# A change to a kernel

A Trainium2 kernel in Tile for eight cores. Each change is traced through the code before it is run; then its result is given, and at the end why.

## The inputs

From the reference program:

~~~python
D_MODEL = 1024
BATCH = 1
SEQ = 256
DEPTH = 1
CHUNK = 64
Q_BLOCK = 128
HG_HEADS = 8
HG_DK = 128
HG_DV = D_MODEL // HG_HEADS
HG_KW = HG_HEADS * HG_DK
HG_VW = HG_HEADS * HG_DV
FOX_HEADS = 8
FOX_DH = 128
FOX_W = FOX_HEADS * FOX_DH
MEM_LEN = 256
MEM_HEADS = 4
MEM_DH = D_MODEL // MEM_HEADS
D_FF = 2816
N_BRANCH = 2
EPS = 1e-6
IN_SPLITS = [HG_KW, HG_KW, HG_VW, HG_VW, FOX_W, FOX_W, FOX_W, FOX_HEADS, N_BRANCH * D_MODEL]
IN_COLS = sum(IN_SPLITS)
IN_OFFSETS = list(np.cumsum(IN_SPLITS)[:-1])
kernel_name = "hgrn2_fox_macaron_sandwich_hybrid"
_drawn_inputs = setup_float32
def setup_float32(seed: int = 0) -> dict:
    key = jax.random.key(0)
    ks = iter(jax.random.split(key, 40))
    f32 = jnp.float32
    def w(shape, fan_in):
        return jax.random.normal(next(ks), shape, f32) * (fan_in ** -0.5)
    def gain(shape):
        return 1.0 + 0.05 * jax.random.normal(next(ks), shape, f32)
    L, D = DEPTH, D_MODEL
    return {
        "x": jax.random.normal(next(ks), (BATCH, SEQ, D), f32),
        "mem": jax.random.normal(next(ks), (BATCH, MEM_LEN, D), f32),
        "ffn1_pre_g": gain((L, D)),
        "ffn1_w_in": w((L, D, 2 * D_FF), D),
        "ffn1_w_down": w((L, D_FF, D), D_FF),
        "ffn1_post_g": gain((L, D)),
        "mix_pre_g": gain((L, D)),
        "w_in": w((L, D, IN_COLS), D),
        "hg_lb_logits": 0.5 * jax.random.normal(next(ks), (L + 1, HG_HEADS, HG_DK), f32),
        "hg_norm_g": gain((L, HG_VW)),
        "fox_f_bias": 1.0 + 0.5 * jax.random.normal(next(ks), (L, FOX_HEADS), f32),
        "w_branch_a": w((L, HG_VW, D), HG_VW),
        "w_branch_b": w((L, FOX_W, D), FOX_W),
        "b_gate": 0.02 * jax.random.normal(next(ks), (L, N_BRANCH * D), f32),
        "w_out": w((L, D, D), D),
        "mix_post_g": gain((L, D)),
        "mem_pre_g": gain((L, D)),
        "mem_kv_g": gain((L, D)),
        "w_mq": w((L, D, D), D),
        "w_mkv": w((L, D, 2 * D), D),
        "w_mo": w((L, D, D), D),
        "mem_post_g": gain((L, D)),
        "ffn2_pre_g": gain((L, D)),
        "ffn2_w_in": w((L, D, 2 * D_FF), D),
        "ffn2_w_down": w((L, D_FF, D), D_FF),
        "ffn2_post_g": gain((L, D)),
    }
def setup_float32(seed=0):
    import zlib
    import numpy as np
    out = dict(_drawn_inputs(seed))
    spreads = {}
    factors = {'b_gate': 8.0, 'ffn2_pre_g': 2.951, 'ffn2_post_g': 4.199}
    for name, (base, spread) in spreads.items():
        noise = np.random.default_rng([zlib.crc32(name.encode()), seed]).standard_normal(out[name].shape)
        drawn = base * np.exp(spread * noise) if base else spread * noise
        out[name] = __import__('jax').numpy.asarray(drawn.astype(out[name].dtype))
    for name, factor in factors.items():
        out[name] = (out[name] * factor).astype(out[name].dtype)
    return out
def setup_inputs():
    return {k: jnp.asarray(v).astype(jnp.bfloat16) for k, v in setup_float32(0).items()}
~~~

## The kernel

This version passes the check below. Parts that the changes do not touch are left out, as marked.

~~~python
from concourse import mybir, bass
AF = mybir.ActivationFunctionType
ALU = mybir.AluOpType
AX = mybir.AxisListType
ET = mybir.EngineType
F32 = mybir.dt.float32
BF = mybir.dt.bfloat16
I8 = mybir.dt.int8
G8 = [list(range(8))]
CORES = ("core_a", "core_b", "hbm")
EPS = 1e-6
NEG = -1.0e30
# ... lines 13 to 21 left out
def kernel(tc, ins, outs):
# ... lines 23 to 25 left out
    mm = nc.tensor.matmul
    act = nc.scalar.activation
    tt = nc.vector.tensor_tensor
    ts = nc.vector.tensor_scalar
    stt = nc.vector.scalar_tensor_tensor
    def own(n):
        return bass.ds(pid * n, n)
    with (
        tc.sbuf_pool(name="const", bufs=1) as cp,
        tc.sbuf_pool(name="wts", bufs=1) as wp,
        tc.sbuf_pool(name="work", bufs=1) as sp,
        tc.sbuf_pool(name="tmp", bufs=2) as tp,
        tc.psum_pool(name="pw", bufs=1) as pwp,
        tc.psum_pool(name="ps", bufs=7) as pp,
        tc.manual_schedule(engines={ET.PE, ET.Activation, ET.DVE, ET.Pool, ET.SP}),
    ):
        zer = cp.tile([128, 256], BF, name="zer")
        nc.vector.memset(zer[:], 0.0)
        warm_ps = pwp.tile([128, 512], F32, name="warm_ps")
        def warm(n):
            for _ in range(n):
                mm(warm_ps[:, 0:256], zer[:, 0:128], zer[:], start=True, stop=True)
        def psum(name):
            return pp.tile([128, 512], F32, name=name, tag="bank")
        def psum_b(name):
            return pp.tile([128, 1024], BF, name=name, tag="bank")
        def wt(name, shape, dt=F32, tag=None):
            return sp.tile(shape, dt, name=name, tag=tag or "t_" + name)
# ... lines 54 to 59 left out
        for kb in range(8):
            nc.sync.dma_start(out=w1[:, kb], in_=w1_src[kb, :, :, own(352)])
        m_in = [wt(f"m_in{t}", [128, 1024], BF) for t in range(2)]
        for t in range(2):
            nc.sync.dma_start(out=m_in[t][:], in_=ins["mem"][0, t * 128:(t + 1) * 128, :])
# ... lines 65 to 70 left out
        ident = cp.tile([128, 128], BF, name="ident")
        nc.vector.memset(ident[:], 1.0)
        nc.gpsimd.affine_select(out=ident[:], in_=ident[:], compare_op=ALU.is_equal, fill=0.0, base=0,
                                pattern=[[-1, 128]], channel_multiplier=1)
        g_pre = cp.tile([8, 128], BF, name="g_pre")
        nc.gpsimd.dma_start(out=g_pre[:], in_=ins["ffn1_pre_g"][0, :].rearrange("(b c) -> b c", c=128))
        gr = cp.tile([80, 128], BF, name="gr")
# ... lines 78 to 80 left out
        epst = cp.tile([128, 1], F32, name="epst")
        nc.vector.memset(epst[:], EPS)
        ones = cp.tile([128, 128], BF, name="ones")
        nc.vector.memset(ones[:], 1.0)
        ones_f = cp.tile([128, 256], F32, name="ones_f")
        nc.vector.memset(ones_f[:], 1.0)
        keep = [cp.tile([128, 256], I8, name=f"keep{i}") for i in range(2)]
        causal = cp.tile([128, 128], BF, name="causal")
        identf = cp.tile([128, 128], F32, name="identf")
        for i in range(2):
            nc.vector.memset(keep[i][:], 1.0)
        nc.vector.memset(causal[:], 0.0)
        for i in range(2):
            nc.gpsimd.affine_select(out=keep[i][:], in_=keep[i][:], compare_op=ALU.is_ge, fill=0.0, base=-128 * i,
                                    pattern=[[1, 256]], channel_multiplier=-1)
        nc.gpsimd.affine_select(out=causal[:], in_=causal[:], compare_op=ALU.is_ge, fill=NEG, base=0,
                                pattern=[[-1, 128]], channel_multiplier=1)
        nc.gpsimd.tensor_copy(identf[:], ident[:])
        pick = cp.tile([128, 32], F32, name="pick")
        nc.gpsimd.tensor_copy(pick[:], ident[:, 0:32])
        for q in range(1, 4):
            nc.gpsimd.tensor_tensor(pick[:], pick[:], ident[:, 32 * q:32 * q + 32], ALU.add)
        side = cp.tile([128, 8], F32, name="side")
# ... lines 104 to 111 left out
        fb_row = cp.tile([128, 1], BF, name="fb_row")
        nc.vector.memset(fb_row[:], 0.0)
        nc.sync.dma_start(out=fb_row[0:1, :], in_=ins["fox_f_bias"][0:1, bass.ds(pid, 1)])
        w_in = ins["w_in"][0]
        wx_t = wp.tile([128, 8, 8, 128], BF, name="wx", tag="w16")
        wx = wx_t[:, 0:7]
        def load_x(*gs):
            for g in gs:
                nc.sync.dma_start(out=wx[:, g], in_=w_in[:, 1024 * g:1024 * g + 1024].rearrange("(kb p) c -> p kb c", p=128)[:, :, own(128)])
        load_x(1, 0)
        wf = cp.tile([128, 8, 1], BF, name="wf")
        wg = wp.tile([128, 8, 256], BF, name="wg")
        wkv = wp.tile([128, 8, 256], BF, name="wkv")
        nc.sync.dma_start(out=wkv[:], in_=ins["w_mkv"][0].rearrange("(kb p) c -> p kb c", p=128)[:, :, own(256)])
        is_v = cp.tile([128, 1], F32, name="is_v")
        nc.sync.dma_start(out=is_v[:], in_=side[:, bass.ds(pid, 1)])
        wba = wp.tile([128, 1024], BF, name="wba")
        wbb = wp.tile([128, 1024], BF, name="wbb")
        def gate(ap):
            nc.gpsimd.memset(ap, 0.0)
# ... lines 132 to 138 stand in the diff
            gate(w[0:1, ks[0], 0:1])
            src = ins[name][0].rearrange("(kb p) d -> p kb d", p=128)
            for i in ks:
# ... lines 142 to 149 stand in the diff
            return load_sq("w_out", "wo", None, range(0, 6))
        def loads_3():
            wmq = load_sq("w_mq", "wmq")
            wmo = load_sq("w_mo", "w16")
            w2 = wp.tile([128, 8, 2, 352], BF, name="w2", tag="w_ffn")
# ... lines 155 to 158 left out
        def xbuf(name, f, tag=None):
            return (wt("s_" + name, [128, 8, f], BF, tag=tag), wt("r_" + name, [128, 8, f], BF))
# ... lines 161 to 164 left out
        a2a_g = xbuf("g", 64)
# ... lines 166 to 174 left out
        recvs = [p[1] for p in a2a_f1 + a2a_b + [a2a_a, a2a_g]] + h1_r + h2_r + [kv_r, o_rt]
        with tc.collective(replica_groups=G8, shared_outs=[r[:] for r in recvs], sems=len(recvs) + 5) as cc:
# ... lines 177 to 181 left out
            def send_each(pair):
                src, dst = pair
                sem = cc.sems[next(sem_i)]
                inc = cc.remote_dma_broadcast_einops(dst[:], src[:], remote_sem=sem, rearrange="R P S F -> S P R F")
                return lambda: cc.wait_inc(sem, inc, acquire=[dst[:]])
            def rstd_of(ss, name, n):
                l = tp.tile([128, n], F32, name=name + "_l", tag=f"l{n}")
                r = tp.tile([128, n], F32, name=name + "_r", tag=f"r{n}", bufs=4)
# ... lines 190 to 201 stand in the diff
                pss = [psum_b("tr") for _ in range(4)]
                for t in range(2):
                    if t == 1:
                        mid()
                    for b in range(8):
                        j = b % 2
                        nc.tensor.transpose(pss[b // 2][:, j * 256 + t * 128:j * 256 + t * 128 + 128],
                                            xn[t][:, b * 128:(b + 1) * 128], ident[:])
                end()
                for b2 in range(4):
                    ps = pss[b2]
                    if b2 % 2 == 0:
                        tt(hT[:, 2 * b2:2 * b2 + 2, :], ps[:, 0:512].rearrange("p (b r) -> p b r", b=2),
                           gain[:, 2 * b2:2 * b2 + 2].unsqueeze(2).to_broadcast([128, 2, 256]), ALU.mult)
                    else:
                        for j in range(2):
                            b = 2 * b2 + j
                            act(hT[:, b, :], ps[:, j * 256:(j + 1) * 256], AF.Copy, scale=gain[:, b:b + 1])
                return hT
            def gcol(i):
                return gt[:, 8 * i:8 * i + 8]
            def bc(g, n=8):
                return g.unsqueeze(2).to_broadcast([128, n, 32])
            def v3(ap, n=8):
                return ap.rearrange("p (b r) -> p b r", b=n)
            def rowbc(r, n=8):
                return r.unsqueeze(1).to_broadcast([128, n, 32])
            def hs(h):
                return slice(128 * h, 128 * h + 128)
            class Junction:
                def __init__(self, name, gp, gn, eng):
                    self.name, self.gp, self.gn = name, gp, gn
                    self.gpn = cp.tile([128, 8], F32, name=name + "_gpn")
                    eng.tensor_tensor(self.gpn[:], gp, gn, ALU.mult)
                    gp2 = cp.tile([128, 8], F32, name=name + "_gp2")
                    eng.tensor_tensor(gp2[:], gp, gp, ALU.mult)
                    self.G2 = wt(name + "_G2", [128, 8, 128], BF, tag="t_G2")
                    eng.tensor_copy(self.G2[:], gp2[:].unsqueeze(2).to_broadcast([128, 8, 128]))
                def prepare(self, x, sx, eng):
# ... lines 241 to 243 left out
                    eng.tensor_tensor(v3(self.xg[:]), v3(x[:]), bc(self.gp), ALU.mult)
                    eng.tensor_tensor(v3(self.xgn[:]), v3(x[:]), bc(self.gn), ALU.mult)
                def run(self, y, dst, send, fill):
# ... lines 247 to 251 left out
                    sy, ss = psum(n + "_sy"), psum(n + "_ss")
                    for h in range(2):
                        act(sq[:, hs(h)], y[h], AF.Square)
                        tt(p1[:, hs(h)], y[h], self.xg[:, hs(h)], ALU.mult)
                    for b in range(8):
                        mm(sy[:, 0:32], ones[:], sq[:, b * 32:(b + 1) * 32], start=b == 0, stop=b == 7)
                    for b in range(8):
                        mm(ss[:, 0:32], self.G2[:, b, :], sq[:, b * 32:(b + 1) * 32], start=b == 0, stop=b == 7)
                    for b in range(8):
                        mm(ss[:, 32:64], ones[:], p1[:, b * 32:(b + 1) * 32], start=b == 0, stop=b == 7)
                    fill()
                    l = tp.tile([128, 32], F32, name=n + "_l", tag="j_l")
                    sv = tp.tile([128, 32], F32, name=n + "_sv", tag="j_sv")
                    r1 = tp.tile([128, 32], F32, name=n + "_r1", tag="j_r1")
                    v = tp.tile([128, 32], F32, name=n + "_v", tag="j_v")
                    u = tp.tile([128, 32], F32, name=n + "_u", tag="j_u")
                    act(l[:], sy[:, 0:32], AF.Ln, bias=epst[:], scale=1.0 / 1024)
                    act(sv[:], l[:], AF.Exp, scale=0.5)
                    ts(v[:], sy[:, 0:32], 1.0 / 1024, EPS, ALU.mult, ALU.add)
                    tt(v3(gyn[:, hs(0)], 4), v3(y[0], 4), bc(self.gpn[:, 0:4], 4), ALU.mult)
                    tt(v[:], v[:], self.sx[:], ALU.mult)
                    tt(v3(gyn[:, hs(1)], 4), v3(y[1], 4), bc(self.gpn[:, 4:8], 4), ALU.mult)
                    tt(v[:], v[:], ss[:, 0:32], ALU.add)
                    tt(u[:], ss[:, 32:64], sv[:], ALU.mult)
                    stt(u[:], u[:], 2.0, v[:], ALU.mult, ALU.add)
                    l2_ = tp.tile([128, 32], F32, name=n + "_l2", tag="j_l2")
                    r2 = tp.tile([128, 32], F32, name=n + "_r2", tag="j_r2")
                    act(l2_[:], u[:], AF.Ln, scale=1.0 / 1024)
                    act(r2[:], l2_[:], AF.Exp, scale=-0.5)
                    act(r1[:], l[:], AF.Exp, scale=-0.5)
                    m1 = wt("j_m1", [128, 128])
                    nc.gpsimd.tensor_tensor(v3(m1[:], 4), v3(self.xgn[:, hs(1)], 4), rowbc(sv[:], 4), ALU.mult)
                    nc.gpsimd.tensor_tensor(m1[:], m1[:], gyn[:, hs(1)], ALU.add)
                    tt(v3(self.xgn[:, hs(0)], 4), v3(self.xgn[:, hs(0)], 4), rowbc(sv[:], 4), ALU.mult)
                    tt(gyn[:, hs(0)], gyn[:, hs(0)], self.xgn[:, hs(0)], ALU.add)
                    tt(v3(dst[:, hs(0)], 4), v3(gyn[:, hs(0)], 4), rowbc(r2[:], 4), ALU.mult)
                    ret = [send(0)] if send else None
                    tt(v3(dst[:, hs(1)], 4), v3(m1[:], 4), rowbc(r2[:], 4), ALU.mult)
                    if send:
                        ret.append(send(1))
                    for h in range(2):
                        tt(v3(gy[:, hs(h)], 4), v3(y[h], 4), bc(self.gp[:, 4 * h:4 * h + 4], 4), ALU.mult)
                    def residual():
                        xn = tp.tile([128, 256], F32, name=n + "_x", tag="xres")
                        sx2 = wt(n + "_sx", [128, 32])
                        nc.gpsimd.tensor_tensor(v3(gy[:]), v3(gy[:]), rowbc(r1[:]), ALU.mult)
                        nc.gpsimd.tensor_tensor(xn[:], self.x[:], gy[:], ALU.add)
# ... lines 299 to 302 left out
            def ffn_up(rhs, w, name, waits):
                nj = [128, 128, 96]
                gu = [psum(f"{name}_gu{j}") for j in range(3)]
# ... lines 306 to 308 left out
                for i, ks in enumerate(halves):
                    if waits:
                        waits[i]()
                    for j in range(3):
                        for kb in ks:
                            for g in range(2):
                                mm(gu[j][0:nj[j], g * 256:(g + 1) * 256], w[:, kb, g, j * 128:j * 128 + nj[j]], rhs(kb),
                                   start=kb == 0 and g == 0, stop=kb == 7, skip_group_check=True)
                for j in range(3):
                    n = nj[j]
                    sl = tp.tile([128, 256], F32, name="sl", tag="sl")
                    act(sl[0:n], gu[j][0:n, 0:256], AF.Silu)
                    tt(ac[0:n, j, :], sl[0:n], gu[j][0:n, 256:512], ALU.mult)
                nc.scalar.preload_act_table_set(TAB_LN)
                return ac
            def ffn_down(ac, wd, pairs, name, mid=None):
                nj = [128, 128, 96]
                waits = []
                for h in range(2):
                    s, _ = pairs[h]
                    pss = [psum(f"{name}_d") for _ in range(2)]
                    for js in ((0, 1), (2,)) if h == 0 else ((0, 1, 2),):
                        for q in range(2):
                            for i in range(2):
                                b = 4 * h + 2 * q + i
                                for j in js:
                                    mm(pss[q][:, i * 256:(i + 1) * 256], wd[0:nj[j], j, b * 128:(b + 1) * 128],
                                       ac[0:nj[j], j, :], start=i == 0 and j == 0, stop=j == 2, skip_group_check=True)
                    for q in range(2):
# ... lines 338 to 341 left out
                        else:
                            nc.scalar.copy(o, i_)
                    waits.append(send_each(pairs[h]))
# ... lines 345 to 347 left out
            def ffn_reduce(waits, pairs, name, fill=lambda h: None):
                ys = []
                for h in range(2):
                    fill(h)
                    y = psum(f"{name}_y{h}")
                    waits[h]()
                    for src in range(8):
                        mm(y[:, 0:128], ident[:], pairs[h][1][:, src, :], start=src == 0, stop=src == 7)
                    ys.append(y[:, 0:128])
                return ys
            warm(12)
            gpre = cp.tile([128, 8], F32, name="gpre")
            gp_ps = psum_b("g_ps")
            def gains_pre():
                nc.tensor.transpose(gp_ps[:, 0:8], g_pre[:], ident[0:8, 0:8])
                nc.vector.tensor_copy(gpre[:], gp_ps[:, 0:8])
            hT = transp(x_in, gpre[:], "hT", gains_pre)
            scr = wt("x_scr", [128, 4, 1024], BF, tag="t_d_all")
# ... lines 366 to 372 stand in the diff
            gu = [psum(f"f1_gu{j}") for j in range(3)]
            ac = wt("f1_act", [128, 3, 256], BF, tag="act")
            rb_ps = psum("rb_ps")
            rb = wt("rb", [128, 256], tag="t_j_xgn")
            def up_mm(kb, j):
                for g in range(2):
                    mm(gu[j][0:nj[j], g * 256:(g + 1) * 256], w1[:, kb, g, j * 128:j * 128 + nj[j]], hT[:, kb, :],
                       start=kb == 0 and g == 0, stop=kb == 7, skip_group_check=True)
# ... lines 381 to 383 left out
            for j in range(3):
                for kb in range(4, 8):
                    up_mm(kb, j)
                if j == 0:
                    for t in range(2):
                        mm(rb_ps[:, 128 * t:128 * t + 128], ones_f[:, 0:128], dgx[:, t, :], start=True, stop=True)
                    nc.scalar.copy(rb[:], rb_ps[:, 0:256])
            for j in range(3):
                n = nj[j]
                sl = tp.tile([128, 256], F32, name="sl", tag="sl")
                ul = tp.tile([128, 256], F32, name="ul", tag="ul")
                tt(sl[0:n], gu[j][0:n, 0:256], rb[0:n], ALU.mult)
                act(sl[0:n], sl[0:n], AF.Silu)
                tt(ul[0:n], gu[j][0:n, 256:512], rb[0:n], ALU.mult)
                (nc.gpsimd if j < 1 else nc.vector).tensor_tensor(ac[0:n, j, :], sl[0:n], ul[0:n], ALU.mult)
            gt = cp.tile([128, 80], F32, name="gt")
            x0 = tp.tile([128, 256], F32, name="x0", tag="xres")
            def gains():
                ps_gt = psum_b("gt_ps")
                nc.tensor.transpose(ps_gt[:, 0:80], gr[:], ident[0:80, 0:80])
                ps_xo = psum_b("xo_ps")
                for b in range(8):
                    nc.tensor.transpose(ps_xo[:, b * 32:(b + 1) * 32], x_own[:, b * 128:(b + 1) * 128], ident[0:32, 0:32])
                nc.vector.tensor_copy(gt[:], ps_gt[:, 0:80])
                nc.vector.tensor_copy(x0[:], ps_xo[:, 0:256])
            memT = transp(m_in, gcol(4), "memT", lambda: None, gains)
            sq0 = wt("sq0", [128, 256], BF, tag="t_j_sq")
            act(sq0[:], x0[:], AF.Square)
            (g_f1post, g_mixpre, g_mixpost, g_mempre, g_memkv, g_mempost, g_f2pre, g_f2post) = [gcol(i) for i in range(8)]
            g_hg = gt[:, 64:65]
            nc.gpsimd.tensor_scalar(g_f1post, g_f1post, 0.5, None, ALU.mult)
# ... lines 415 to 428 stand in the diff
            ps = psum("sx0")
            for b in range(8):
# ... lines 431 to 446 stand in the diff
                    mm(k_ps[:, 256 * j:256 * j + 256], wkv[:, kb, 128 * j:128 * j + 128], memT[:, kb, :], start=kb == 0, stop=kb == 7)
            y = ffn_reduce(w_f1, a2a_f1, "f1", lambda h: mem_k(0, range(4 * h, 4 * h + 4)))
            rbm_ps = psum("rbm_ps")
            def mem_kv():
                for t in range(2):
                    mm(rbm_ps[:, 128 * t:128 * t + 128], ones_f[:, 0:128], dgm[:, t, :], start=True, stop=True)
                mem_k(1)
                for t in range(2):
                    for kb in range(8):
                        mm(v_ps[:, 256 * t:256 * t + 256], memT[:, kb, t * 128:(t + 1) * 128], wkv[:, kb, :],
# ... lines 457 to 464 stand in the diff
            kh = wt("kh", [128, 512], BF, tag="t_qk")
            tt(kh[:].rearrange("p (j m) -> p j m", j=2), k_ps[:].rearrange("p (j m) -> p j m", j=2),
# ... lines 467 to 485 stand in the diff
                for kb in ks:
                    mm(ps, w(kb), h1v[kb // 4][:, kb % 4], start=kb == 0, stop=kb == 7, skip_group_check=True)
            def sig_lanes(x, e, sg):
                act(e, x, AF.Exp, scale=-1.0)
                act(sg, e, AF.Ln, bias=1.0)
                act(sg, sg, AF.Exp, scale=-1.0)
            ps_f, ps_q, ps_c = psum("ps_f"), psum("ps_q"), psum("ps_c")
            for h in range(2):
                w_h1[h]()
                ks = range(4 * h, 4 * h + 4)
                proj(ps_f[:, 0:256], lambda kb: wx[:, 1, kb, :], ks)
# ... lines 497 to 509 stand in the diff
                for kb in range(8):
                    mm(ps_v[:, t * 256:t * 256 + 256], h1c[:, kb, 128 * t:128 * t + 128], wx[:, 2:7:4, kb, :],
                       start=kb == 0, stop=kb == 7)
            xf = wt("xf", [128, 256], tag="rows1")
            ts(xf[:], ps_f[:, 0:256], -43.0, None, ALU.max)
            e_f, l1, l2 = wt("e_f", [128, 256]), wt("l1", [128, 256]), wt("l2", [128, 256])
            act(e_f[:], xf[:], AF.Exp, scale=-1.0)
            act(l1[:], e_f[:], AF.Ln, bias=1.0)
            act(l2[:], e_f[:], AF.Ln, bias=1.0, scale=lbc)
            xq, s_q = wt("xq", [128, 256]), wt("s_q", [128, 256])
            ts(xq[:], ps_q[:, 0:256], -43.0, None, ALU.max)
            w_kv = send_all(kv_r, kv_s[:])
            b, bk = wt("b", [128, 256]), wt("bk", [128, 256])
            stt(bk[:], xf[:], nlo, l1[:], ALU.add, ALU.add)
# ... lines 524 to 533 stand in the diff
            b_mr = b_m.rearrange("p (c r) o -> p c r o", c=8)
            bk_c = bk[:].rearrange("p (c s) -> p c s", c=8)
            def kb_half(t, h):
                return t[:, 512 * h:512 * h + 512].rearrange("p (c r s) -> p c r s", c=4, r=4)
            lv = [(1280, 32), (1536, 64), (1792, 128)]
            def level(off, w, eng):
                n = 128 // w
                bv = b[:].rearrange("p (n h i) -> p n h i", n=n, h=2)
                bkv = bk[:].rearrange("p (n h i) -> p n h i", n=n, h=2)
                ref = bv[:, :, 0, w - 1:w].to_broadcast([128, n, w])
                eng.tensor_tensor(d_all[:, off + 128:off + 256].rearrange("p (n i) -> p n i", n=n), bv[:, :, 1, :], ref, ALU.subtract)
# ... lines 545 to 550 stand in the diff
               b[:].rearrange("p (n i) -> p n i", i=8), b_m.to_broadcast([128, 32, 8]), ALU.subtract)
            for h in range(2):
                tt(kb_half(d_all, h), b_mr[:, 4 * h:4 * h + 4].to_broadcast([128, 4, 4, 32]),
                   bk_c[:, 4 * h:4 * h + 4, :].unsqueeze(2).to_broadcast([128, 4, 4, 32]), ALU.subtract)
            level(*lv[2], nc.vector)
            act(e_all[:, 1024:1280], d_all[:, 1024:1280], AF.Exp)
            for h in range(2):
                act(e_all[:, 512 * h:512 * h + 512], d_all[:, 512 * h:512 * h + 512], AF.Exp)
# ... lines 559 to 575 stand in the diff
            vv = wt("vv", [128, 2, 2, 128], BF)
            nc.scalar.copy(vv[:].rearrange("p t c v -> p (t c v)"), ps_v[:])
            act(sg[:], sg[:], AF.Ln, bias=1.0)
            act(sg[:], sg[:], AF.Exp, scale=-1.0)
            ps_s = psum("ps_s")
            for i in (1, 0):
# ... lines 582 to 588 stand in the diff
            for c in range(8):
                i, p0 = c // 4, 32 * (c % 4)
                for r in range(4):
                    t0 = 32 * c + 8 * r
                    mm(ps_a[p0:p0 + 32, i * 256 + t0:i * 256 + t0 + 8],
                       e_all[:, (4 * c + r) * 32:(4 * c + r) * 32 + 32], e_all[:, 1024 + t0:1024 + t0 + 8],
                       start=True, stop=True, skip_group_check=True, tile_position=(0, p0))
            off = lv[0][0]
            for n in range(4):
                i, p0 = n // 2, 64 * (n % 2)
                t0 = 64 * n + 32
                mm(ps_a[p0:p0 + 32, i * 256 + t0:i * 256 + t0 + 32],
                   e_all[:, off + 32 * n:off + 32 * n + 32], e_all[:, off + 128 + 32 * n:off + 160 + 32 * n],
                   start=True, stop=True, skip_group_check=True, tile_position=(0, p0))
            off = lv[1][0]
            for n in range(2):
                mm(ps_a[0:64, 64:128] if n == 0 else ps_a[0:64, 256 + 192:512],
                   e_all[:, off + 64 * n:off + 64 * n + 64], e_all[:, off + 128 + 64 * n:off + 192 + 64 * n],
# ... lines 607 to 635 stand in the diff
            ps_t = psum("pt_ps")
            mm(ps_t[:, 128:256], pes[1][:, 0:128], ident[:], start=True, stop=True)
            mm(ps_t[:, 256:384], pes[1][:, 128:256], ident[:], start=True, stop=True)
            mm(ps_t[:, 0:128], pes[0][:, 0:128], ident[:], start=True, stop=True)
            pt = wt("pt", [128, 384], BF)
# ... lines 641 to 654 stand in the diff
                    ps = psum(name)
                    for i in range(2):
                        bl = 2 * q + i
                        mm(ps[:, i * 256:(i + 1) * 256], w[:, bl * 128:(bl + 1) * 128], o[:], start=True, stop=True)
                    o_ = s[q // 2][:, :, (q % 2) * 64:(q % 2) * 64 + 64].rearrange("p s (b r) -> p b s r", b=2)
                    i_ = ps[:].rearrange("p (b s r) -> p b s r", b=2, s=8)
                    if q % 2 == 0:
                        nc.vector.tensor_copy(o_, i_)
                    else:
# ... lines 664 to 697 stand in the diff
                w_b[h]()
                for src in range(8):
                    mm(ps_yb[h][:, 0:128], ident[:], a2a_b[h][1][:, src, :], start=src == 0, stop=src == 7)
            w_g()
            gr_ = a2a_g[1][:].rearrange("p (g q) (j r) -> p g (q j) r", g=2, j=2)
            nc.gpsimd.tensor_tensor(v3(ya[:, hs(1)], 4), v3(ya[:, hs(1)], 4), gr_[:, 0, 4:8], ALU.mult)
            tt(v3(ya[:, hs(0)], 4), v3(ya[:, hs(0)], 4), gr_[:, 0, 0:4], ALU.mult)
            for h in range(2):
                tt(v3(yb[:, hs(h)], 4), v3(ps_yb[h][:, 0:128], 4), gr_[:, 1, 4 * h:4 * h + 4], ALU.mult)
                tt(ym[:, hs(h)], ya[:, hs(h)], yb[:, hs(h)], ALU.add)
            def square_mm(w, r, name):
                pss = [psum(name + str(h)) for h in range(2)]
                for ks, bs in ((range(4), range(8)), (range(4, 8), range(4)), (range(4, 8), range(4, 8))):
                    for kb in ks:
                        for b_ in bs:
                            mm(pss[b_ // 4][:, (b_ % 4) * 32:(b_ % 4) * 32 + 32], w[:, kb, b_ * 128:(b_ + 1) * 128],
                               r[:, kb * 32:(kb + 1) * 32], start=kb == 0 and b_ % 4 == 0, stop=kb == 7, skip_group_check=True)
# ... lines 715 to 717 left out
            x2, _ = j2.run(z, hm, None, lambda: warm(10))
# ... lines 719 to 724 left out
            ts(qm[:, 128:256], z[1], 1.0 / 16, None, ALU.mult)
            w_kv()
            ps_m = psum("ps_m")
            for h in range(4):
                for k in range(2):
                    bl = 2 * h + k
                    mm(ps_m[32 * h:32 * h + 32, 0:256], qm[:, bl * 32:(bl + 1) * 32], kv_r[:, h, 256 * k:256 * k + 256],
                       start=k == 0, stop=k == 1, skip_group_check=True, tile_position=(0, 32 * h))
            st = wt("stm", [128, 3])
            nc.vector.tensor_reduce(st[:, 0:1], ps_m[:, 0:256], axis=AX.X, op=ALU.max, negate=True)
            pm = wt("pm", [128, 256], BF)
            act(pm[:], ps_m[:, 0:256], AF.Exp, bias=st[:, 0:1])
            ps = psum("pm_ps")
            for t in range(2):
                mm(ps[:, t * 128:(t + 1) * 128], pm[:, t * 128:(t + 1) * 128], ident[:], start=True, stop=True)
            pmt = wt("pmt", [128, 256], BF)
            nc.vector.tensor_copy(pmt[:], ps[:, 0:256])
            ps_ms = psum("ps_ms")
            for t in range(2):
                mm(ps_ms[:, 0:128], ones[:], pmt[:, t * 128:(t + 1) * 128], start=t == 0, stop=t == 1)
            rs = wt("rs", [128, 128])
            act(rs[:], ps_ms[:, 0:128], AF.Ln)
            act(rs[:], rs[:], AF.Exp, scale=-1.0)
            om = wt("om", [128, 256], BF)
            for hh in range(2):
                ps_mo = psum("ps_mo")
# ... lines 751 to 755 left out
                tt(om[:, hs(hh)].rearrange("p (h k r) -> p h k r", h=2, k=2),
                   ps_mo[:, 0:128].rearrange("p (h k r) -> p h k r", h=2, k=2),
                   rs[:, 64 * hh:64 * hh + 64].rearrange("p (h r) -> p h r", h=2).unsqueeze(2).to_broadcast([128, 2, 2, 32]), ALU.mult)
            z = square_mm(wmo, om, "mo")
            wd2 = wp.tile([128, 3, 1024], BF, name="wd2", tag="w_down")
            x3, w_h2 = j3.run(z, h2_s, lambda h: send_all(h2_r[h], h2_s[:, hs(h)]), lambda: warm(14))
            gate(wd2[0:1, 0, 0:1])
# ... lines 763 to 766 left out
            ps_xr = psum("xr_ps")
            def xr_mm(bs):
                for b_ in bs:
                    q = b_ // 2
                    nc.tensor.transpose(ps_xr[32 * q:32 * q + 32, (b_ % 2) * 128:(b_ % 2) * 128 + 128],
                                        x3[:, b_ * 32:(b_ + 1) * 32], identf[:], tile_position=(0, 32 * q))
# ... lines 773 to 780 left out
            act(sq[:, hs(0)], y[0], AF.Square)
            tt(v3(gy[:, hs(0)], 4), v3(y[0], 4), bc(g_f2post[:, 0:4], 4), ALU.mult)
            act(sq[:, hs(1)], y[1], AF.Square)
            tt(v3(gy[:, hs(1)], 4), v3(y[1], 4), bc(g_f2post[:, 4:8], 4), ALU.mult)
            ps_ss = psum("f_ss")
            for b_ in range(8):
                mm(ps_ss[:, 0:32], ones[:], sq[:, b_ * 32:(b_ + 1) * 32], start=b_ == 0, stop=b_ == 7)
            r1 = rstd_of(ps_ss[:, 0:32], "f_r", 32)
            ps = psum_b("o_ps")
            for b_ in range(8):
                q = b_ // 2
                nc.tensor.transpose(ps[32 * q:32 * q + 32, (b_ % 2) * 128:(b_ % 2) * 128 + 128],
                                    gy[:, b_ * 32:(b_ + 1) * 32], ident[:], tile_position=(0, 32 * q))
            rc = wt("rc", [128, 33])
            stt(rc[:, 1:33], r1[:], 1.0, pick[:], ALU.mult, ALU.mult, accum_out=rc[:, 0:1])
            stt(o_s[:], ps[:, 0:256], rc[:, 0:1], xr[:], ALU.mult, ALU.add)
            w_o = [send_all(o_r[q], o_s[32 * q:32 * q + 32]) for q in range(4)]
            for q in range(4):
                w_o[q]()
                eng = nc.sync if q % 2 == 0 else nc.scalar
                eng.dma_start(out=out[0][:, q * 256:(q + 1) * 256].rearrange("(r p) c -> p r c", p=32), in_=o_r[q][:])
~~~

## The check

Each version is built for the chip and then run in the instruction-level simulator with its race detector on. The run must end, and the outputs must be finite and agree with the reference within bounds. A version can fail by a data race, a semaphore race, a deadlock, NaN or inf, wrong values, a read of memory that it has not written, or a refusal by the build. The simulator fills memory that was never written with NaN and refuses most reads of bytes that still belong to an earlier tile. Tile gives a tile its slot at its first write; tiles of one tag take their slots in the order in which the code first writes them, while other ready work may be reordered; a deadlock over slots is found when the kernel is built.

## Change 1, to the kernel above

~~~diff
--- before.py
+++ after.py
@@ -132,7 +132,7 @@
         def loads_1():
             gate(wf[0:1, 0, 0:1])
             nc.sync.dma_start(out=wf[:], in_=w_in[:, 7168:7176].rearrange("(kb p) c -> p kb c", p=128)[:, :, bass.ds(pid, 1)])
-            load_x(4, 5)
+            load_x(4, 5, 3)
         def load_sq(name, tag, w=None, ks=range(8)):
             if w is None:
                 w = wp.tile([128, 8, 1024], BF, name=name + "_sb", tag=tag)
@@ -142,8 +142,8 @@
                 nc.sync.dma_start(out=w[:, i], in_=src[:, i, :])
             return w
         def loads_2():
-            gate(wx[0:1, 3, 0, 0:1])
-            load_x(3, 2, 6)
+            gate(wx[0:1, 2, 0, 0:1])
+            load_x(2, 6)
             nc.sync.dma_start(out=wg[:], in_=w_in[:, 7176:9224].rearrange("(kb p) c -> p kb c", p=128)[:, :, own(256)])
             nc.sync.dma_start(out=wba[:], in_=ins["w_branch_a"][0])
             nc.sync.dma_start(out=wbb[:], in_=ins["w_branch_b"][0])
@@ -190,12 +190,13 @@
                 act(l[:], ss, AF.Ln, bias=epst[:], scale=1.0 / 1024)
                 act(r[:], l[:], AF.Exp, scale=-0.5)
                 return r
-            def row_ss(x_, junk, eng):
-                ss = tp.tile([128, 1], F32, name="ss", tag="ss", bufs=4)
+            def row_ss(x_, junk, eng, ss=None):
+                if ss is None:
+                    ss = tp.tile([128, 1], F32, name="ss", tag="ss", bufs=4)[:]
                 if eng is nc.scalar:
-                    act(junk, x_, AF.Square, accum_out=ss[:])
+                    act(junk, x_, AF.Square, accum_out=ss)
                 else:
-                    eng.scalar_tensor_tensor(junk, x_, 1.0, x_, ALU.mult, ALU.mult, accum_out=ss[:])
+                    eng.scalar_tensor_tensor(junk, x_, 1.0, x_, ALU.mult, ALU.mult, accum_out=ss)
                 return ss
             def transp(xn, gain, name, mid=lambda: None, end=lambda: None):
                 hT = wt(name, [128, 8, 256], BF)
@@ -366,7 +367,7 @@
             xss = [row_ss(x_in[0][:], scr[:, 0, :], nc.vector), row_ss(x_in[1][:], scr[:, 1, :], nc.scalar)]
             dgx = wt("dgx", [128, 2, 128], F32, tag="t_j_xg")
             for t in range(2):
-                rx = rstd_of(xss[t][:], f"rx{t}", 1)
+                rx = rstd_of(xss[t], f"rx{t}", 1)
                 ts(dgx[:, t, :], identf[:], rx[:], None, ALU.mult)
             nc.scalar.preload_act_table_set(TAB_SILU)
             nj = [128, 128, 96]
@@ -415,14 +416,12 @@
             nc.gpsimd.tensor_scalar(g_f2post, g_f2post, 0.5, None, ALU.mult)
             A = wt("A", [128, 2, 256], BF)
             nc.gpsimd.memset(A[:], 0.0)
-            fbx = cp.tile([128, 256], BF, name="fbx")
-            nc.gpsimd.tensor_copy(fbx[:], fb_row[:].to_broadcast([128, 256]))
             j1 = Junction("j1", g_f1post, g_mixpre, nc.gpsimd)
             j1.prepare(x0, None, nc.gpsimd)
             mscr = wt("m_scr", [128, 2, 1024], BF, tag="t_d_all")
-            mss = [None] * 2
+            mss = cp.tile([128, 2], F32, name="mss")
             def mem_ss():
-                mss[1] = row_ss(m_in[1][:], mscr[:, 1, :], nc.scalar)
+                row_ss(m_in[1][:], mscr[:, 1, :], nc.scalar, mss[:, 1:2])
             w_f1 = ffn_down(ac, wd1, a2a_f1, "f1", mem_ss)
             nc.scalar.preload_act_table_set(TAB_LN)
             loads_1()
@@ -431,16 +430,29 @@
                 mm(ps[:, 0:32], ones[:], sq0[:, b * 32:(b + 1) * 32], start=b == 0, stop=b == 7)
             j1.sx = wt("sx0", [128, 32])
             ts(j1.sx[:], ps[:, 0:32], 1024 * EPS, None, ALU.add)
-            mss[0] = row_ss(m_in[0][:], mscr[:, 0, :], nc.vector)
-            rm = [rstd_of(mss[t][:], f"rm{t}", 1) for t in range(2)]
+            lbt = cp.tile([128, 5], F32, name="lbt")
+            pts = nc.gpsimd.tensor_scalar
+            nc.gpsimd.tensor_tensor(lbt[:, 0:1], gt[:, 68:69], gt[:, 67:68], ALU.subtract)
+            pts(lbt[:, 0:1], lbt[:, 0:1], 43.0, -43.0, ALU.min, ALU.max)
+            act(lbt[:, 1:2], lbt[:, 0:1], AF.Exp)
+            act(lbt[:, 2:3], lbt[:, 1:2], AF.Ln, bias=1.0)
+            act(lbt[:, 3:4], lbt[:, 2:3], AF.Exp, scale=-1.0)
+            nc.gpsimd.tensor_tensor(lbt[:, 4:5], lbt[:, 2:3], lbt[:, 0:1], ALU.subtract)
+            pts(lbt[:, 3:4], lbt[:, 3:4], 2.5e-8, None, ALU.max)
+            lbc, nlo = lbt[:, 3:4], lbt[:, 4:5]
+            nbg = cp.tile([128, 2], F32, name="nbg")
+            pts(nbg[:], gt[:, 65:67], -1.0, None, ALU.mult)
+            row_ss(m_in[0][:], mscr[:, 0, :], nc.vector, mss[:, 0:1])
+            rm2 = rstd_of(mss[:], "rm", 2)
+            rm = [rm2[:, t:t + 1] for t in range(2)]
             dgm = wt("dgm", [128, 2, 128], F32, tag="t_b")
             for t in range(2):
-                nc.gpsimd.tensor_scalar(dgm[:, t, :], identf[:], rm[t][:], None, ALU.mult)
+                nc.gpsimd.tensor_scalar(dgm[:, t, :], identf[:], rm[t], None, ALU.mult)
             is_k = cp.tile([128, 1], F32, name="is_k")
             nc.gpsimd.tensor_scalar(is_k[:], is_v[:], -1.0, 1.0, ALU.mult, ALU.add)
             rmv = [tp.tile([128, 1], F32, name=f"rmv{t}", tag="rmv") for t in range(2)]
             for t in range(2):
-                nc.gpsimd.tensor_tensor(rmv[t][:], rm[t][:], is_v[:], ALU.mult)
+                nc.gpsimd.tensor_tensor(rmv[t][:], rm[t], is_v[:], ALU.mult)
             k_ps, v_ps = psum("k_ps"), psum("v_ps")
             def mem_k(j, kbs=range(8)):
                 for kb in kbs:
@@ -457,8 +469,9 @@
                            start=kb == 0, stop=kb == 7)
             x1, w_h1 = j1.run(y, h1_s, lambda h: send_all(h1_r[h], h1_s[:, hs(h)]), mem_kv)
             wo = loads_2()
-            wf_b = cp.tile([128, 8, 128], BF, name="wf_b")
-            nc.gpsimd.tensor_copy(wf_b[:], wf[:].to_broadcast([128, 8, 128]))
+            tri = cp.tile([128, 2, 256], BF, name="tri")
+            for i in range(2):
+                nc.gpsimd.tensor_copy(tri[:, i, :], keep[i][:])
             x1, sx1 = x1()
             rbm = wt("rbm", [128, 256], tag="t_bk")
             act(rbm[:], rbm_ps[:, 0:256], AF.Copy, scale=is_k[:])
@@ -467,19 +480,6 @@
                rbm[:].unsqueeze(1).to_broadcast([128, 2, 256]), ALU.mult)
             for t in range(2):
                 stt(kv_s[:, 256 * t:256 * t + 256], v_ps[:, 256 * t:256 * t + 256], rmv[t][:], kh[:, 256 * t:256 * t + 256], ALU.mult, ALU.add)
-            lbt = cp.tile([128, 6], F32, name="lbt")
-            tt(lbt[:, 0:1], gt[:, 68:69], gt[:, 67:68], ALU.subtract)
-            ts(lbt[:, 0:1], lbt[:, 0:1], 43.0, -43.0, ALU.min, ALU.max)
-            act(lbt[:, 0:1], lbt[:, 0:1], AF.Exp)
-            ts(lbt[:, 1:2], lbt[:, 0:1], 1.0, None, ALU.add)
-            nc.vector.reciprocal(lbt[:, 1:2], lbt[:, 1:2])
-            tt(lbt[:, 2:3], lbt[:, 0:1], lbt[:, 1:2], ALU.mult)
-            ts(lbt[:, 3:4], lbt[:, 1:2], 2.5e-8, None, ALU.max)
-            act(lbt[:, 4:5], lbt[:, 2:3], AF.Ln)
-            ts(lbt[:, 5:6], lbt[:, 4:5], -1.0, None, ALU.mult)
-            lbc, nlo = lbt[:, 3:4], lbt[:, 5:6]
-            nbg = cp.tile([128, 2], F32, name="nbg")
-            ts(nbg[:], gt[:, 65:67], -1.0, None, ALU.mult)
             h1v = [h1_r[h][:].rearrange("p s (b r) -> p b s r", b=4) for h in range(2)]
             h1c = wt("h1c", [128, 8, 256], BF, tag="t_hT")
             def proj(ps, w, ks=range(8), stop=True):
@@ -497,13 +497,14 @@
                 proj(ps_q[:, 0:256], lambda kb: wx[:, 0, kb, :], ks)
                 nc.gpsimd.tensor_copy(h1c[:, 4 * h:4 * h + 4].rearrange("p b (s r) -> p s b r", r=32),
                                       h1_r[h][:].rearrange("p s (b r) -> p s b r", b=4))
-            mm(ps_c[:, 0:256], ones[:], fbx[:], start=True, stop=False, skip_group_check=True)
-            for kb in range(8):
-                mm(ps_c[:, 0:256], wf_b[:, kb, :], h1v[kb // 4][:, kb % 4], start=False, stop=kb == 7, skip_group_check=True)
             ps_g = psum("ps_g")
             proj(ps_g[:, 0:256], lambda kb: wx[:, 3, kb, :])
             ps_k = psum("ps_k")
             proj(ps_k[:, 0:256], lambda kb: wx[:, 4, kb, :])
+            for t in range(2):
+                mm(ps_c[:, t:t + 1], ones[:], fb_row[:], start=True, stop=False, skip_group_check=True)
+                for kb in range(8):
+                    mm(ps_c[:, t:t + 1], h1c[:, kb, 128 * t:128 * t + 128], wf[:, kb, :], start=False, stop=kb == 7, skip_group_check=True)
             proj(ps_k[:, 256:512], lambda kb: wx[:, 5, kb, :])
             ps_v = psum("ps_v")
             for t in range(2):
@@ -524,10 +525,12 @@
             nc.vector.tensor_tensor_scan(b[:], l2[:], l1[:], 0.0, ALU.add, ALU.subtract)
             tt(bk[:], bk[:], b[:], ALU.add)
             sig_lanes(xq[:], s_q[:], s_q[:])
-            za = wt("za", [128, 256])
-            zf = wt("zf", [128, 256])
-            act(za[:], ps_c[:, 0:256], AF.Abs)
+            za = cp.tile([128, 2], F32, name="za")
+            zf = cp.tile([128, 2], F32, name="zf")
+            act(za[:], ps_c[:, 0:2], AF.Abs)
             act(za[:], za[:], AF.Exp, scale=-1.0)
+            act(za[:], za[:], AF.Ln, bias=1.0)
+            nc.vector.tensor_copy(zf[:], ps_c[:, 0:2])
             d_all = wt("d_all", [128, 2048])
             e_all = wt("e_all", [128, 2048], BF)
             b_m = b[:].rearrange("p (n i) -> p n i", i=8)[:, :, 3:4]
@@ -545,6 +548,15 @@
                 eng.tensor_tensor(d_all[:, off:off + 128].rearrange("p (n i) -> p n i", n=n), ref, bkv[:, :, 0, :], ALU.subtract)
             level(*lv[0], nc.gpsimd)
             level(*lv[1], nc.gpsimd)
+            nz = cp.tile([128, 2], F32, name="nz")
+            pts(nz[:], zf[:], 0.0, None, ALU.min)
+            nc.gpsimd.tensor_tensor(nz[:], za[:], nz[:], ALU.subtract)
+            z_hl = wt("z_hl", [128, 2, 2, 128], BF, tag="t_h1_s")
+            for p in range(2):
+                for t in range(2):
+                    pts(z_hl[:, t, p, :], ones[:], nz[:, t:t + 1], None, ALU.mult)
+                if p == 0:
+                    nc.gpsimd.tensor_tensor(nz[:], nz[:], z_hl[:, :, 0, 0], ALU.subtract)
             j2 = Junction("j2", g_mixpost, g_mempre, nc.gpsimd)
             j2.prepare(x1, sx1, nc.gpsimd)
             tt(d_all[:, 1024:1280].rearrange("p (n i) -> p n i", i=8),
@@ -559,17 +571,14 @@
             qq = wt("qq", [128, 256], BF)
             tt(qq[:], s_q[:], xq[:], ALU.mult)
             tt(e_all[:, 1024:1280], e_all[:, 1024:1280], qq[:], ALU.mult)
-            act(za[:], za[:], AF.Ln, bias=1.0)
-            stt(zf[:], ps_c[:, 0:256], 0.0, za[:], ALU.min, ALU.subtract)
             qk = wt("qk", [128, 512], BF)
-            nc.scalar.copy(qk[:], ps_k[:])
+            act(qk[:, 0:256], ps_k[:, 0:256], AF.Copy, scale=1.0 / 128.0 ** 0.5)
+            nc.scalar.copy(qk[:, 256:512], ps_k[:, 256:512])
             act(e_all[:, 1280:2048], d_all[:, 1280:2048], AF.Exp)
             for off, w in lv:
                 n = 128 // w
                 ev = e_all[:, off + 128:off + 256].rearrange("p (n i) -> p n i", n=n)
                 tt(ev, ev, qq[:].rearrange("p (n h i) -> p n h i", n=n, h=2)[:, :, 1, :], ALU.mult)
-            cn = wt("cn", [128, 256])
-            nc.vector.tensor_tensor_scan(cn[:], ones_f[:], zf[:], 0.0, ALU.mult, ALU.subtract)
             sg = wt("sg", [128, 256])
             act(sg[:], ps_g[:, 0:256], AF.Exp, scale=-1.0)
             ts(sg[:], sg[:], 1.0e18, None, ALU.min)
@@ -582,7 +591,10 @@
                 n = 128 + 128 * i
                 s_ = ps_s[:, 256 * i:256 * i + n]
                 mm(s_, qk[:, i * 128:(i + 1) * 128], qk[:, 256:256 + n], start=True, stop=False, skip_group_check=True)
-                mm(s_[:, n - 128:n], ident[:], causal[:], start=False, stop=True, skip_group_check=True)
+                mm(s_[:, n - 128:n], ident[:], causal[:], start=False, stop=False, skip_group_check=True)
+                for u in range(i + 1):
+                    for p in range(2):
+                        mm(s_[:, 128 * u:n], z_hl[:, u, p, :], tri[:, u, 128 * u:n], start=False, stop=(u, p) == (i, 1), skip_group_check=True)
             ps_a = psum("ps_a")
             for i in range(2):
                 mm(ps_a[:, 256 * i:256 * i + 256], zer[:, 0:128], zer[:], start=True, stop=True, skip_group_check=True)
@@ -607,29 +619,21 @@
                    start=True, stop=True, skip_group_check=True)
             off = lv[2][0]
             mm(ps_a[:, 128:256], e_all[:, off:off + 128], e_all[:, off + 128:off + 256], start=True, stop=True, skip_group_check=True)
-            sbs, sts, pes = [None] * 2, [None] * 2, [None] * 2
-            def fox_max(i):
+            sts, pes = [None] * 2, [None] * 2
+            for i in (1, 0):
                 n = 128 + 128 * i
-                sbs[i] = sb = wt(f"sb{i}", [128, 256], tag=f"t_m_in{i}")
-                stt(sb[:, 0:n], ps_s[:, 256 * i:256 * i + n], 1.0 / 128.0 ** 0.5, cn[:, 0:n], ALU.mult, ALU.add)
-                sts[i] = st = wt(f"st{i}", [128, 3])
-                nc.vector.tensor_reduce(st[:, 0:1], sb[:, 0:n], axis=AX.X, op=ALU.max, negate=True)
-            def fox_exp(i):
+                sts[i] = st = wt(f"st{i}", [128, 1])
+                nc.vector.tensor_reduce(st[:], ps_s[:, 256 * i:256 * i + n], axis=AX.X, op=ALU.max, negate=True)
+            for i in (1, 0):
                 n = 128 + 128 * i
                 pes[i] = pe = wt(f"pe{i}", [128, 256], BF)
-                act(pe[:, 0:n], sbs[i][:, 0:n], AF.Exp, bias=sts[i][:, 0:1])
-            fox_max(1)
-            fox_max(0)
-            fox_exp(1)
-            fox_exp(0)
+                act(pe[:, 0:n], ps_s[:, 256 * i:256 * i + n], AF.Exp, bias=sts[i][:])
             nc.vector.copy_predicated(A[:, 0, :], keep[0][:], ps_a[:, 0:256])
             nc.vector.copy_predicated(A[:, 1, 128:256], keep[1][:, 128:256], ps_a[:, 384:512])
             gl = sg
             stt(gl[:], ps_g[:, 0:256], g_hg, sg[:], ALU.mult, ALU.mult)
-            ps_w = psum("ps_w")
-            for j in range(2):
-                proj(ps_w[:, 256 * j:256 * j + 256], lambda kb: wg[:, kb, 128 * j:128 * j + 128])
-            warm(2)
+            ps_w = [psum(f"ps_w{j}") for j in range(2)]
+            proj(ps_w[0][:, 0:256], lambda kb: wg[:, kb, 0:128])
             ps_oa = psum("ps_oa")
             mm(ps_oa[:, 0:256], vv[:, 0, 0, :], A[:, 0, :], start=True, stop=False, skip_group_check=True)
             mm(ps_oa[:, 128:256], vv[:, 1, 0, :], A[:, 1, 128:256], start=False, stop=True, skip_group_check=True)
@@ -641,14 +645,15 @@
             nc.scalar.copy(pt[:], ps_t[:, 0:384])
             oa = wt("oa", [128, 256], BF)
             tt(oa[:], ps_oa[:, 0:256], gl[:], ALU.mult)
+            gx = wt("gx", [128, 512], tag="rows0")
+            for j in range(2):
+                act(gx[:, 256 * j:256 * j + 256], ps_w[j][:, 0:256], AF.Exp, bias=nbg[:, j:j + 1], scale=-1.0)
             act(a2a_a[0][:, :, 256:288], ps_oa[:, 0:256].rearrange("p (s r) -> p s r", s=8), AF.Square)
+            proj(ps_w[1][:, 0:256], lambda kb: wg[:, kb, 128:256])
             ps_ob, ps_os = psum("ps_ob"), psum("ps_os")
             for ps, l0, l1_ in ((ps_ob, vv[:, 0, 1, :], vv[:, 1, 1, :]), (ps_os, ones[:], ones[:])):
                 mm(ps[:, 0:256], l0, pt[:, 0:256], start=True, stop=False, skip_group_check=True)
                 mm(ps[:, 128:256], l1_, pt[:, 256:384], start=False, stop=True, skip_group_check=True)
-            gx = wt("gx", [128, 512], tag="rows0")
-            for j in range(2):
-                act(gx[:, 256 * j:256 * j + 256], ps_w[:, 256 * j:256 * j + 256], AF.Exp, bias=nbg[:, j:j + 1], scale=-1.0)
             def branch(w, o, s, name, sent=lambda h: None):
                 ret = []
                 for q in range(4):
@@ -664,34 +669,34 @@
                         nc.scalar.copy(o_, i_)
                         ret.append(sent(q // 2))
                 return ret
+            ro = wt("ro", [128, 256])
+            act(ro[:], ps_os[:, 0:256], AF.Ln)
+            act(ro[:], ro[:], AF.Exp, scale=-1.0)
+            ob = wt("ob", [128, 256], BF)
+            ts(gx[:], gx[:], 1.0e18, None, ALU.min)
+            tt(ob[:], ps_ob[:, 0:256], ro[:], ALU.mult)
             branch(wba, oa, [a2a_a[0][:, :, 128 * h:128 * h + 128] for h in range(2)], "br_a")
             w_a = send_each(a2a_a)
-            ro = wt("ro", [128, 256], tag="t_cn")
-            act(ro[:], ps_os[:, 0:256], AF.Ln)
-            act(ro[:], ro[:], AF.Exp, scale=-1.0)
-            ts(gx[:], gx[:], 1.0e18, None, ALU.min)
-            ob = wt("ob", [128, 256], BF)
-            tt(ob[:], ps_ob[:, 0:256], ro[:], ALU.mult)
             w_b = branch(wbb, ob, [p[0] for p in a2a_b], "br_b", lambda h: send_each(a2a_b[h]))
+            act(gx[:], gx[:], AF.Ln, bias=1.0)
+            act(a2a_g[0][:].rearrange("p s (j r) -> p j s r", j=2),
+                gx[:].rearrange("p (j s r) -> p j s r", j=2, s=8), AF.Exp, scale=-1.0)
+            w_g = send_each(a2a_g)
             load_sq("w_out", "wo", wo, range(6, 8))
             w_a()
             ps_ss = psum("ps_ss")
             for src in range(8):
                 mm(ps_ss[:, 0:32], ones[:], a2a_a[1][:, src, 256:288], start=src == 0, stop=src == 7)
             ra = rstd_of(ps_ss[:, 0:32], "ra", 32)
-            act(gx[:], gx[:], AF.Ln, bias=1.0)
-            act(a2a_g[0][:].rearrange("p s (j r) -> p j s r", j=2),
-                gx[:].rearrange("p (j s r) -> p j s r", j=2, s=8), AF.Exp, scale=-1.0)
-            w_g = send_each(a2a_g)
             wmq, wmo, w2 = loads_3()
             warm(6)
             ps_ya = psum("ps_ya")
             for src in range(8):
                 mm(ps_ya[:, 0:256], ident[:], a2a_a[1][:, src, 0:256], start=src == 0, stop=src == 7)
-            ya = wt("ya", [128, 256], tag="t_za")
+            ya = wt("ya", [128, 256], tag="t_ya")
             tt(v3(ya[:]), v3(ps_ya[:, 0:256]), rowbc(ra[:]), ALU.mult)
             warm(6)
-            yb = wt("yb", [128, 256], tag="t_zf")
+            yb = wt("yb", [128, 256], tag="t_yb")
             ym = wt("ym", [128, 256], BF)
             ps_yb = [psum(f"ps_yb{h}") for h in range(2)]
             for h in range(2):
~~~

### Trace

1. The diff, hunk by hunk.
   - Loads: `load_x(4, 5, 3)` moves wx group 3 into `loads_1`. The gate moves to group 2.
   - `row_ss` takes an optional AP `ss`; the callers drop one `[:]`.
   - `fbx` goes; `mss` becomes one [128,2] tile.
   - `lbt` and `nbg` move up, mostly to Pool. `rm` becomes two columns of `rm2`, tags l2 and r2.
   - `wf_b` goes; `tri` [128,2,256] BF comes.
   - `ps_c` becomes two columns, written after `ps_k`'s first half.
   - `za` and `zf` become [128,2]; `nz` and `z_hl` (tag t_h1_s) are new; `cn` goes. `qk`'s first half is scaled.
   - The score matmuls gain z_hl/tri terms. Max and exp read `ps_s` directly.
   - `ps_w` becomes two tiles of tag bank; `gx` (tag rows0) moves ahead of the `a2a_a` Square.
   - `ro`/`ob` and the `a2a_g` send move; `ro`, `ya` and `yb` change tags.

2. Loads. Does group 3 lose its order? `gate` only memsets a corner element so that the DMA has an earlier write to follow. Group 3 has no reader before `proj(ps_g[:, 0:256], lambda kb: wx[:, 3, kb, :])`, and its DMA is issued in `loads_1`, called above that. The gate on group 2 still precedes `load_x(2, 6)`. Closed: the writer comes first.

3. `mss`. Column 1 is written by `row_ss(m_in[1][:], mscr[:, 1, :], nc.scalar, mss[:, 1:2])`, passed to `ffn_down` as `mid`; its call lies in the left-out lines. Column 0 is written by the DVE just before `rstd_of(mss[:], "rm", 2)`. The consumers use `rm[t]`, a [128,1] AP, with no second `[:]` needed. Under the printed lines both columns have a named writer, column 1 through `mid`.

4. `lbt`. With d the clamped difference: column 1 = e^d, column 2 = ln(1+e^d), column 3 = exp(-column 2) = 1/(1+e^d), column 4 = ln(1+e^d) - d. The removed block had column 3 = max(1/(1+e^d), 2.5e-8) and nlo = -ln(e^d/(1+e^d)), which equals ln(1+e^d) - d. Same values. Largest d is 43, so e^43 is finite in fp32. `gt` is SBUF, so Pool may read it. Closed.

5. `ps_c`. For t=0 the bias matmul is `ones[:]` against `fb_row[:]`, which is nonzero only in row 0, so each of the 128 output partitions gets the bias. Then kb 0 to 7 add `h1c[:, kb, 0:128]` times `wf[:, kb, :]`, giving one logit per token. For t=1, `start=True` clears the bank's bits again: does that break column 0? The Trainium skill's PSUM page says that bits, not data, are cleared, and column 0 had its last matmul at kb=7, earlier on the PE. Closed. `h1c` is written by Pool for h=0 and 1 above, in the (s r) token order that `ps_v` also uses.

6. The forget term. `nz` = ln(1+e^-|z|) - min(z,0) = -log sigmoid(z). `z_hl` p=0 is its bf16 rounding, p=1 the residue. `tri[:, i, k]` is `keep[i]`: 1 where k >= j + 128i. The matmul yields the sum over j <= k of nz[j], identical over query rows, which is the old `cn`. For i=0: u=0, columns 0:128, stop at (0,1). For i=1: u=0 covers 0:256, u=1 covers 128:256, stop at (1,1). `qk[:, 0:256]` now carries 1/sqrt(128), so no scale is missing from max or exp. Closed.

7. `z_hl` shares the slot of `h1_s`. The j1 send is its last reader; Tile orders the Pool write behind the release. `z_hl` is 2*2*128*2 = 1024 bytes per partition, so growth is small.

8. `ps_s`. DVE reduces i=1, then i=0; ACT then exponentiates with `bias=sts[i][:]`. Each exp reads the columns that its matmuls wrote, 0:128 or 256:512. DVE and ACT read one bank, which Tile serialises. Closed.

9. `ps_w`. Who writes each tile before its first read? In the new order:
   - `ps_w = [psum(f"ps_w{j}") for j in range(2)]`, which only names two tiles.
   - `proj(ps_w[0][:, 0:256], lambda kb: wg[:, kb, 0:128])`: eight matmuls, kb=0 with start, into tile 0.
   - The `ps_oa` matmuls, the `ps_t` matmuls, the `pt` copy, `oa`.
   - `for j in range(2): act(gx[:, 256 * j:256 * j + 256], ps_w[j][:, 0:256], AF.Exp, bias=nbg[:, j:j + 1], scale=-1.0)`.
   - the `a2a_a` Square.
   - `proj(ps_w[1][:, 0:256], lambda kb: wg[:, kb, 128:256])`.

   Trip j=0 reads tile 0, written. Trip j=1 reads `ps_w[1][:, 0:256]`, and its only writer is two statements further down. Could an earlier line write tile 1? The list is created a line above `proj(ps_w[0]...)`, and every line between that and the gx loop is printed; none names `ps_w[1]`. In the old code both `proj` calls into the one `ps_w` stood above the gx loop.

10. What does the read meet? Dependencies follow code order, so the later matmul is ordered after the ACT read, as a write after a read, not before it. At the read the tile has had no first write, so it holds no bank; any bank it might name holds another tile's data or nothing written. No schedule reverses this. A wait cannot be the first symptom, since no edge makes the ACT wait for that proj. The finding is a read of a tile that was never written.

11. Remaining places. Counting first writes on tag bank: ps_f, ps_q, ps_g, ps_k, ps_c, ps_v, ps_s, ps_a, ps_w0, ps_oa, ps_t, ps_w1, ps_ob, ps_os. With 7 slots in turn, ps_a follows ps_f, ps_w0 follows ps_q, ps_oa follows ps_g, ps_t follows ps_k, ps_w1 follows ps_c, ps_ob follows ps_v and ps_os follows ps_s. The last readers of those older tiles (`xf`, `xq`, `gl`, the two `qk` copies, the `zf` copy, `vv`, the two exps) all stand above, so no slot cycle appears. `ro` and `ob` read `ps_os` and `ps_ob` after their matmuls. The `a2a_g` send follows the Ln and Exp on `gx`, and `w_g()` is still called later.

12. Weighing. One certain fault: the j=1 exponential reads `ps_w[1]` ahead of its projection, on every schedule. The rest of the rewrite keeps its values and order as far as printed. Nothing earlier is shown to fail. The forecast is a refusal of a read of memory that was never written.

Verdict before the run: it reads memory that it has not written, or goes out of bounds (chance of passing: 3 in 100).

### Result

The version read memory that it had not written, or went out of bounds.

~~~text
concourse.bass_interp.WorkerFailure: Worker process crashed during simulation: 1 (exit code 1), 2 (exit code 1), 3 (exit code 1), 4 (exit code 1), 5 (exit code 1), 6 (exit code 1), 7 (exit code 1), 8 (exit code 1)
Worker 1 raised RuntimeError: Attempt to read data for psum tensor ps_w1_875 (id: 38) accessed memory that's potentially conflicting with
- ps_v_717 (line 49, id: 34)
(The other workers' errors are in this exception's `raised`, and on stderr.)
~~~

## Trying a fix

Steps 9 and 10 found this fault: the read of psum tensor ps_w1_875 (id 38) is trip `j=1` of the `gx` exponential, ahead of its projection. The bytes meet ps_v_717 (line 49, id 34). The repair must place that projection before the loop.

~~~diff
--- before.py
+++ after.py
@@ -646,9 +646,9 @@
             oa = wt("oa", [128, 256], BF)
             tt(oa[:], ps_oa[:, 0:256], gl[:], ALU.mult)
+            proj(ps_w[1][:, 0:256], lambda kb: wg[:, kb, 128:256])
             gx = wt("gx", [128, 512], tag="rows0")
             for j in range(2):
                 act(gx[:, 256 * j:256 * j + 256], ps_w[j][:, 0:256], AF.Exp, bias=nbg[:, j:j + 1], scale=-1.0)
             act(a2a_a[0][:, :, 256:288], ps_oa[:, 0:256].rearrange("p (s r) -> p s r", s=8), AF.Square)
-            proj(ps_w[1][:, 0:256], lambda kb: wg[:, kb, 128:256])
             ps_ob, ps_os = psum("ps_ob"), psum("ps_os")
             for ps, l0, l1_ in ((ps_ob, vv[:, 0, 1, :], vv[:, 1, 1, :]), (ps_os, ones[:], ones[:])):
~~~

The exponential now follows all eight matmuls into `ps_w[1]`. Only ACT statements were crossed, so the order on PE, the order on ACT and the sequence of first writes on tag bank stay as they were; no space is added. The last readers of the seven-back tiles still stand above. The remaining risk is a second fault, in the forget term or the slot of `z_hl`, that the crash hid; it weighs little. Chance of passing: 88 in 100.

The patched version was refused by the build.

~~~text
(Matmult: I-1547)Source Kernel "test_kernel:timed_kernel"File "kernel.py",line 776 [INTERNAL_ERROR] [NCC_IBIR151] PSUM partition on transpose matrix multiplication outputs must be 0, got partition 32 instead! - Please open a support ticket at https:/issues/new. You may also be able to obtain more information using the 'XLA_IR_DEBUG' and 'XLA_HLO_DEBUG' environment variables.
~~~

### A second try, on top of the first

The first fault no longer shows; the build now refuses line 776. The change adds five lines net above it, so this is listing line 771, the transpose into `ps_xr[32 * q:32 * q + 32, ...]`. With `b_ = 2`, q is 1 and the output starts at partition 32, where the message wants 0 for a transpose. The change does not edit this line, and the message does not say why the unchanged form passed before; one more tile of tag bank, the second `ps_w`, now comes ahead of it, which is only a possible link. A repair must give the same values without a transpose output at 32. An ordinary matmul with identity as moving operand does, as `ps_m` already uses such tile positions. The `o_ps` transposes have the same form and need an F32 bank.

~~~diff
--- before.py
+++ after.py
@@ -774,6 +774,6 @@
                 for b_ in bs:
                     q = b_ // 2
-                    nc.tensor.transpose(ps_xr[32 * q:32 * q + 32, (b_ % 2) * 128:(b_ % 2) * 128 + 128],
-                                        x3[:, b_ * 32:(b_ + 1) * 32], identf[:], tile_position=(0, 32 * q))
+                    mm(ps_xr[32 * q:32 * q + 32, (b_ % 2) * 128:(b_ % 2) * 128 + 128],
+                       x3[:, b_ * 32:(b_ + 1) * 32], identf[:], start=True, stop=True, skip_group_check=True, tile_position=(0, 32 * q))
             xr_mm(range(4))
             w_f2 = ffn_down(ac, wd2, a2a_f2, "f2")
@@ -792,9 +792,9 @@
                 mm(ps_ss[:, 0:32], ones[:], sq[:, b_ * 32:(b_ + 1) * 32], start=b_ == 0, stop=b_ == 7)
             r1 = rstd_of(ps_ss[:, 0:32], "f_r", 32)
-            ps = psum_b("o_ps")
+            ps = psum("o_ps")
             for b_ in range(8):
                 q = b_ // 2
-                nc.tensor.transpose(ps[32 * q:32 * q + 32, (b_ % 2) * 128:(b_ % 2) * 128 + 128],
-                                    gy[:, b_ * 32:(b_ + 1) * 32], ident[:], tile_position=(0, 32 * q))
+                mm(ps[32 * q:32 * q + 32, (b_ % 2) * 128:(b_ % 2) * 128 + 128],
+                   gy[:, b_ * 32:(b_ + 1) * 32], ident[:], start=True, stop=True, skip_group_check=True, tile_position=(0, 32 * q))
             rc = wt("rc", [128, 33])
             stt(rc[:, 1:33], r1[:], 1.0, pick[:], ALU.mult, ALU.mult, accum_out=rc[:, 0:1])
~~~

Each product with identity gives the same 32 by 128 block at the same partitions, so the refused transpose form is gone from both places. Each block is a single closed matmul; a later start in its quadrant clears bits and no data. Both tiles still fill one bank of 2 KiB, and the sequence of tag bank is unchanged. The new risk is that the build refuses an fp32 matmul at column tile 32, or that another refusal stands behind this one. Chance of passing: 66 in 100.

The patched version passed the check.

The run confirms that the read before its write is gone and that the build accepts both matmul forms; no run tested either alone, nor the version on a chip. It cures the read. The second try's "A repair must give the same values without a transpose output at 32" is too strong: the kernel before the change passed with those transposes, so what drew the refusal stays open. The patch gives up both transposes. The reader of `ps_xr` lies in left-out lines, so that it gets the same values there rests on the pass.

## Why change 1 failed

The deciding rule comes from the stated check and the code: a tile must be written, in code order, before it is read. Dependencies follow code order, so a projection written below the loop is ordered after the read. Before the change one tile held both halves, and both projections stood above the loop.

The build stated a second rule in its refusal: a transpose matmul's output starts at PSUM partition 0. The `xr_ps` and `o_ps` transposes write at partitions 32, 64 and 96 too, in lines that the change left alone, and the kernel before the change was accepted with them. The form alone therefore does not account for the refusal, and the runs do not show what does. A plain matmul by identity gives the same blocks and is not subject to that rule.

A chip would be harmed by the first fault: the exponential would take whatever the bank held, and `gx` columns 256:512 become the second half of the gates sent in `a2a_g`.

The trace in hindsight. The forecast of the trace was right, and for the real cause. Step 9 decided it, by listing the order and finding `ps_w[1]` without a writer above the read; step 10 drew the right kind of failure.

Step 10's "it holds no bank" does not predict which tile is named; the message supplies it.

Step 11's bank rotation assumed turn-taking over 7 slots, a guess. It lists "ps_w1 follows ps_c", while the message pairs `ps_w1` with `ps_v`. The pairing of the read also shows the slot that the later write would take, so here `ps_w1` follows `ps_v`, not `ps_c`.

Step 12's "One certain fault" held for the simulator, but the build then refused a line that the trace had not weighed. The printed lines gave no ground to expect that, since the same line had passed before.

Step 3 rested on left-out lines for the call of `mid`. The patched version keeps the lines closed in steps 2 to 8, so its pass supports them in the simulator.

To carry over. When one tile is split into several, or the producers of a tile are moved, check for every index of the consuming loop that the writes of all that it reads stand above that read in code order.
